# A change to a kernel

A Trainium2 kernel in raw Bass for eight cores. Each change is traced through the code before it is run; then its result is given, and at the end why.

## The inputs

From the reference program:

~~~python
D_MODEL = 1024
BATCH = 4
SEQ = 4096
DEPTH = 1
ATTN_HEADS = 4
ATTN_HEAD_DIM = 64
ATTN_WIDTH = ATTN_HEADS * 2 * ATTN_HEAD_DIM
CONV_WIDTH = D_MODEL // 2
CONV_K = 3
Q_BLOCK = 128
NORM_EPS = 1e-6
LAMBDA_PARAM_STD = 0.1
IN_SPLITS = (
    ATTN_WIDTH,
    ATTN_WIDTH,
    ATTN_WIDTH,
    ATTN_WIDTH,
    CONV_WIDTH,
    CONV_WIDTH,
    CONV_WIDTH,
    CONV_WIDTH,
    D_MODEL,
    D_MODEL,
)
IN_COLS = sum(IN_SPLITS)
kernel_name = "hybrid_diffattn_shortconv_gated_merge"
def setup_inputs(seed: int = 0) -> dict:
    key = jax.random.key(seed)
    ks = jax.random.split(key, 16)
    f32 = jnp.float32
    nrm = lambda k, shape, s: jax.random.normal(k, shape, f32) * s
    return {
        "x": nrm(ks[0], (BATCH, SEQ, D_MODEL), 1.0),
        "w_in": nrm(ks[1], (DEPTH, D_MODEL, IN_COLS), D_MODEL ** -0.5),
        "lambda_q1": nrm(ks[2], (DEPTH, ATTN_HEAD_DIM), LAMBDA_PARAM_STD),
        "lambda_k1": nrm(ks[3], (DEPTH, ATTN_HEAD_DIM), LAMBDA_PARAM_STD),
        "lambda_q2": nrm(ks[4], (DEPTH, ATTN_HEAD_DIM), LAMBDA_PARAM_STD),
        "lambda_k2": nrm(ks[5], (DEPTH, ATTN_HEAD_DIM), LAMBDA_PARAM_STD),
        "subln_gain": 1.0 + nrm(ks[6], (DEPTH, 2 * ATTN_HEAD_DIM), 0.02),
        "conv_w": nrm(ks[7], (DEPTH, CONV_K, CONV_WIDTH), CONV_K ** -0.5),
        "w_attn_o": nrm(ks[8], (DEPTH, ATTN_WIDTH, D_MODEL), ATTN_WIDTH ** -0.5),
        "w_conv_o": nrm(ks[9], (DEPTH, CONV_WIDTH, D_MODEL), CONV_WIDTH ** -0.5),
        "b_merge": nrm(ks[10], (DEPTH, 2 * D_MODEL), 0.01),
        "w_out": nrm(ks[11], (DEPTH, D_MODEL, D_MODEL), D_MODEL ** -0.5),
        "g_pre": 1.0 + nrm(ks[12], (DEPTH, D_MODEL), 0.02),
        "g_post": 1.0 + nrm(ks[13], (DEPTH, D_MODEL), 0.02),
    }
~~~

## The kernel

This version passes the check below. Parts that the changes do not touch are left out, as marked.

~~~python
import contextlib
import math
import ml_dtypes
import numpy as np
import concourse.bass as bass
import concourse.mybir as mybir
from concourse.bass_utils import run_bass_kernel_spmd
F32 = mybir.dt.float32
BF16 = mybir.dt.bfloat16
AF = mybir.ActivationFunctionType
ALU = mybir.AluOpType
D = 1024
KC = 8
NT = 4096
NOWN = 2048
NB = 16
EPS = 1e-6
LAM_INIT = 0.8 - 0.6 * math.exp(-0.3 * 0)
SLOPES = [2.0 ** (-8.0 * (i + 1) / 4) for i in range(4)]
# ... lines 20 to 34 stand in the diff
BACKLOG = 3.5
AHEAD_MAX = 0.5
CONV_LAG = 1
TAP_RANK = 5
# ... lines 39 to 50 stand in the diff
    def diag(dl, place=None):
        return [(4 * s + dl, [(qb, qb if place is None else place) for qb in range(dl, 4)], True)]
# ... lines 53 to 59 left out
GROUPS = [(s, h) for one, two in ((3, 0), (2, 1)) for h in range(4) for s in (one, two)]
S_ORDER = [3, 0, 2, 1]
UNITS = []
# ... lines 63 to 66 left out
NG = len(GROUPS)
PIECES = [(n, kds) for n in range(NU) for kds in PIECE_KDS]
# ... lines 69 to 71 left out
    return sum(len(cols) for _, cols, _ in UNITS[n][3])
def exp_calls(p):
    n, kds = PIECES[p]
    _, s, h, segs, _, _ = UNITS[n]
# ... lines 76 to 91 stand in the diff
    for j, cols, dg in segs:
        for k, (qb, cb) in enumerate(cols):
# ... lines 94 to 100 left out
def width(k):
    return 32 if k == NSTAT - 1 else 128 * len(STAT[k])
def deal_blocks():
    order = {"pe": [], "act": [], "dve": [], "pool": []}
    clock = {"pe": 0.0, "act": 0.0, "dve": 0.0, "pool": 0.0}
    lag = {"pe": 0.3, "act": 0.25, "dve": 0.25, "pool": 0.3}
# ... lines 107 to 122 stand in the diff
        end[item] = clock[eng] + lag[eng]
    def when(*items):
        t = 0.0
        for it in items:
            if it not in end:
                return None
# ... lines 129 to 136 stand in the diff
        def offer(rank, item, cost, *need):
            t = when(*need)
# ... lines 139 to 152 stand in the diff
                    t = when(block_in(n))
                    if t is not None:
# ... lines 155 to 210 stand in the diff
            assert now < 1000.0
            continue
        t, rank, item, cost = min(ready, key=lambda c: c[1])
        did(eng, item, cost)
        kind = item[0]
        if kind == "part":
            step[item[1]] += 1
            if item[2] == 3:
                value = item[1] + 1
        elif kind == "value":
            value += 1
        elif kind == "tile":
            tiles.append(item[1])
        else:
# ... lines 225 to 232 stand in the diff
    for h in range(1, 4):
        out += [("k", 1, 3, h)] + [("k", 0, t, h) for t in range(4)] + [("q", 0, t, h) for t in S_ORDER]
# ... lines 235 to 243 left out
def deal():
    order = {"pe": [], "act": [], "dve": [], "pool": []}
    clock = {"pe": 0.0, "act": 0.0, "dve": 0.0, "pool": 0.0}
    lag = {"pe": 0.22, "act": 0.13, "dve": 0.13, "pool": 0.15}
    end = {}
    def did(eng, item, cost):
        order[eng].append(item)
        clock[eng] += cost
        end[item] = clock[eng] + lag[eng]
# ... lines 253 to 267 left out
    nx = {"qk": 0, "av": 0, "exp": 0, "z": 0, "tr": 0, "mask": 0, "comb": 0, "w": 0, "conv": 0}
# ... lines 269 to 313 left out
    while True:
# ... lines 315 to 317 left out
        eng = min(clock, key=lambda k: (clock[k], k))
        now = clock[eng]
        cands = []
# ... lines 321 to 439 left out
        if eng == "act":
# ... lines 441 to 462 left out
            if not ready:
                times = [c[0] for c in cands]
                clock["act"] = max(now + 0.02, min(times + [now + 0.3]))
                continue
            ready.sort(key=lambda c: c[1])
            item = ready[0][2]
            if item[0] == "exp":
                nx["exp"] += 1
                did("act", item, sum(0.117 + (a1 - a0) * (c1 - c0) * 128 / 1200.0 for a0, a1, c0, c1, _ in exp_calls(item[1])))
                n = PIECES[item[1]][0]
                if n in MASKED and item[1] == PIECES_OF[n][-1]:
                    vec.append(("mask", n))
            elif item[0] == "copy_a":
                raws.pop(0)
                did("act", item, 0.45)
# ... lines 478 to 481 left out
        if eng == "dve":
            for item in vec:
                kind = item[0]
                rank = 5
# ... lines 486 to 595 left out
        for item in pool_q:
# ... lines 597 to 612 left out
        item, cost = ready[0][1:]
# ... lines 614 to 622 left out
        self.engine = engine
        self.seen = {}
    def wait_ge(self, sem, value):
        if self.seen.get(id(sem), 0) < value:
            self.seen[id(sem)] = value
            self.engine.wait_ge(sem, value)
def build_program():
    nc = bass.Bass("TRN2", target_bir_lowering=False)
    def din(name, shape, dt=F32):
        return nc.dram_tensor(name, list(shape), dt, kind="ExternalInput").ap()
    x_perm = din("x_perm", [NT, D])
# ... lines 634 to 656 left out
    for item in order["pe"]:
        if item[0] in ("av", "avm"):
# ... lines 659 to 669 left out
    with contextlib.ExitStack() as st:
        K = 1024
        ARENA_BYTES = 212736
        arena = st.enter_context(nc.sbuf_tensor("arena", [128, ARENA_BYTES // 2], BF16))
        psum = st.enter_context(nc.psum_tensor("psum", [128, 8, 512], F32))
        def reg(off, nbytes, dt):
            assert off + nbytes <= ARENA_BYTES, (off, nbytes)
            a = arena[:, off // 2:(off + nbytes) // 2]
            return a.bitcast(F32) if dt == F32 else a
        def bank(b):
            return psum[:, b, :]
# ... lines 681 to 683 left out
        def take(n):
            nonlocal o
            r = o
            o += (n + 63) // 64 * 64
            return r
        identb = reg(take(256), 256, BF16)
        mask = reg(take(1024), 1024, BF16).rearrange("p (a q) -> p a q", a=4)
        fsc = reg(take(64), 32, F32)
# ... lines 692 to 694 left out
        small = reg(take(512), 512, F32)
        cw = reg(take(48), 48, F32)
        bm = reg(take(64), 64, F32)
        stats = reg(take(1024), 1024, F32)
# ... lines 699 to 705 stand in the diff
        assert g_off + 4160 <= 9 * K + 512
        assert o <= 9 * K + 512, o
        o = 9 * K + 512
        hTo = reg(take(32 * K), 32 * K, BF16).rearrange("p (a b) -> p a b", a=KC)
        hTh = reg(take(512), 512, BF16).rearrange("p (a b) -> p a b", a=KC)
        v_off = take(33280)
        V = reg(v_off, 33280, BF16).rearrange("p (j h e) -> p j h e", j=32, h=4)
        kt_off = take(32 * K)
        KT = [reg(kt_off + h * 8 * K, 8 * K, BF16) for h in range(4)]
# ... lines 715 to 717 left out
        pt_off = take(12 * K)
# ... lines 719 to 724 left out
        PT = [reg(a, 4 * K, BF16).rearrange("p (a q) -> p a q", a=4) for a in (pt_off, pt_off + 4 * K, pt_off + 8 * K, spare_off)[:NPT]]
        late_ring = [take(2 * K), take(2 * K)]
        r0 = o
        take(20 * K)
        hTp = [reg(take(8 * K), 8 * K, BF16).rearrange("p (a b) -> p a b", a=KC) for _ in range(2)]
# ... lines 730 to 742 stand in the diff
        o = r0
        ring = [reg(a, 2 * K, BF16).rearrange("p (a b) -> p a b", a=KC) for a in [take(2 * K) for _ in range(4)] + late_ring]
# ... lines 745 to 761 left out
        ostage = [reg(a, 4 * K, F32) for a in (wz_off, wz_off + 4 * K, sz_off, spare_off)]
# ... lines 763 to 768 stand in the diff
        S_E2 = small[:, 7:8]
        S_NLAM = small[:, 8:9]
        S_NEGH = small[:, 12:16]
        S_R = [small[:, 16 + 8 * i:24 + 8 * i] for i in range(2)]
        S_L = [small[:, 32 + 8 * i:40 + 8 * i] for i in range(2)]
        S_LL = [small[:, 48 + 8 * i:56 + 8 * i] for i in range(2)]
# ... lines 775 to 786 stand in the diff
        d_wk = [sem(f"wk_landed{h}") for h in range(4)]
# ... lines 788 to 793 left out
        d_xres = [sem(f"xres_landed{b}") for b in range(NOS)]
# ... lines 795 to 807 stand in the diff
        s_normed = sem("columns_normed")
        s_vmm = sem("values_summed")
        s_v = sem("values_stored")
        s_kqmm = sem("keys_summed")
        s_kq = sem("keys_stored")
# ... lines 813 to 854 left out
        def x_source(n):
            kd, i = BLOCKS[n]
# ... lines 857 to 869 stand in the diff
            if what == "k":
                c0 = (kd * 4 + t) * 512
                return KT[h][:, c0:c0 + 512]
            return QT[h][:, t * 512:(t + 1) * 512]
# ... lines 874 to 881 left out
        def partner_keys_used(t):
            return max(k for k, x in enumerate(KQ_EARLY) if x[0] == "k" and x[1:3] == (1, t)) + 1
        def sync_program(engine):
# ... lines 885 to 903 stand in the diff
            engine.dma_start(out=cw, in_=cw_d).then_inc(d_const, 16)
            engine.dma_start(out=bm, in_=bm_d).then_inc(d_const, 16)
            engine.dma_start(out=gainb, in_=gsub.partition_broadcast(128)).then_inc(d_const, 16)
# ... lines 907 to 912 stand in the diff
                if n < NB:
                    if n >= NOS:
                        sp.wait_ge(s_oadd, n - NOS + 1)
                    engine.dma_start(out=xres[n % NOS], in_=x_perm[OUT[n] * 128:(OUT[n] + 1) * 128, :]).then_inc(d_xres[n % NOS], 16)
            sp.wait_ge(s_cgate, 16)
            sp.wait_ge(s_out, NSIDE)
            for n in range(NOS):
                residual(n)
            for n in range(NB - 1):
                sp.wait_ge(s_oadd, n + 1)
                engine.dma_start(out=out_own[OUT[n] * 128:(OUT[n] + 1) * 128, :], in_=ostage[n % NOS]).then_inc(d_out[n % NOS], 16)
                residual(n + NOS)
            sp.wait_ge(s_tail, 4)
            i = OUT[NB - 1]
            engine.dma_start(out=out_own[i * 128:(i + 1) * 128, 0:512], in_=ostage[(NB - 1) % NOS][:, 0:512]).then_inc(d_last[0], 16)
            for b in range(NOS):
                sp.wait_ge(d_out[b], 16 * len(range(b, NB - 1, NOS)))
            sp.wait_ge(d_last[0], 16)
# ... lines 931 to 956 stand in the diff
                kd, i = BLOCKS[n]
# ... lines 958 to 960 left out
                for kc in steps:
                    pe.wait_ge(d_wv[kc // 2], 16)
                    h = hTo[:, kc, i * 128:(i + 1) * 128] if kd == 0 else hTp[(i // 4) % 2][:, kc, (i % 4) * 128:(i % 4 + 1) * 128]
                    mm = engine.matmul(bank(value_bank(n)), lhsT=h, rhs=wv[kc // 2][:, kc % 2, :], start=(kc == 0), stop=(kc == KC - 1))
                if kc == KC - 1:
                    mm.then_inc(s_vmm, 1)
            def kq_step(what, kd, t, h, bk, kc):
                if (what, h) in KQ_RING and (what, kd, t, h) in KQ_LATE:
                    w = ring[KQ_RING[what, h]]
                else:
                    w = wk[h] if what == "k" else wq[h]
                rhs = hTo[:, kc, t * 512:(t + 1) * 512] if kd == 0 else hTp[t % 2][:, kc, :]
# ... lines 973 to 995 stand in the diff
                block_ready(n)
            pe.wait_ge(s_v, 2 * NB)
            pe.wait_ge(s_kq, len(KQ_EARLY))
            def scores(p):
                n, kds = PIECES[p]
                _, s, h, segs, _, _ = UNITS[n]
                for what, kd, t, hh in KQ_LATE:
                    if hh == h and (what == "k" or t == s):
                        pe.wait_ge(s_out, side_at["kq", what, kd, t, hh] + 1)
# ... lines 1005 to 1134 left out
            for n in range(NB):
# ... lines 1136 to 1143 left out
                for half in range(2):
                    for j in range(KC):
                        mm = engine.matmul(bank(b0 + half), lhsT=yT[:, j, i * 128:(i + 1) * 128], rhs=wo[:, j, half * 512:(half + 1) * 512],
                                           start=(j == 0), stop=(j == KC - 1))
                    mm.then_inc(s_omm, 1)
# ... lines 1149 to 1186 stand in the diff
            def exponentials(p):
                n = PIECES[p][0]
# ... lines 1189 to 1197 stand in the diff
                slot = tanh_slot(x)
# ... lines 1199 to 1230 left out
            for n in range(NB - 1):
                b0 = 2 * (n % 4)
                act.wait_ge(s_omm, 2 * n + 2)
                engine.activation(out=junkf.rearrange("p (a n) -> p a n", a=2), in_=psum[:, b0:b0 + 2, :], func=AF.Square,
                                  accum_out=ssf[:, n:n + 1]).then_inc(s_osq, 1)
# ... lines 1236 to 1239 left out
            for half in range(2):
                act.wait_ge(s_omm, 2 * n + half + 1)
                engine.activation(out=junkf[:, half * 512:half * 512 + 512], in_=bank(b0 + half), func=AF.Square,
                                  accum_out=ssf[:, n + half:n + half + 1]).then_inc(s_osq, 1)
            act.wait_ge(s_tail, 3)
            out_root(n)
            act.wait_ge(s_tail, 5)
            i = OUT[n]
# ... lines 1248 to 1294 stand in the diff
                    store_values(item[1])
                if item == ("store", NBLK - 5):
                    ve.wait_ge(d_const, 112)
                    engine.scalar_tensor_tensor(out=lam_t[:, 0:64], in0=lamt[:, 0:64], scalar=1.0, in1=lamt[:, 64:128],
                                                op0=ALU.mult, op1=ALU.mult, accum_out=S_S1).then_inc(s_lamsum, 1)
                    engine.scalar_tensor_tensor(out=lam_t[:, 64:128], in0=lamt[:, 128:192], scalar=1.0, in1=lamt[:, 192:256],
                                                op0=ALU.mult, op1=ALU.mult, accum_out=S_S2).then_inc(s_lamsum, 1)
                    engine.tensor_scalar(out=gainb, in0=gainb, scalar1=float(0.5 * (1.0 - LAM_INIT)), scalar2=None,
                                         op0=ALU.mult).then_inc(s_scaled, 1)
# ... lines 1304 to 1497 left out
            for half in range(2):
                cols = slice(half * 512, half * 512 + 512)
                engine.scalar_tensor_tensor(out=ostage[b][:, cols], in0=ostage[b][:, cols], scalar=rsf[:, n:n + 1], in1=xres[b][:, cols],
                                            op0=ALU.mult, op1=ALU.add).then_inc(s_tail, 1)
        def gpsimd_program(engine):
            po = Once(engine)
# ... lines 1504 to 1547 stand in the diff
                src = w_y[src[1]] if isinstance(src, tuple) else w_chunk[src]
# ... lines 1549 to 1551 left out
            po.wait_ge(s_vmm, 2 * NB)
# ... lines 1553 to 1657 left out
        hi = bf(f)
        lo = bf(f - hi.astype(np.float32))
        per_r.append((mask, f.reshape(128, 8), np.ascontiguousarray(np.stack([hi, lo], axis=3).reshape(128, 16))))
# ... lines 1661 to 1664 left out
        x_perm = np.ascontiguousarray(np.concatenate([xb[r::2], xb[1 - r::2]], axis=0).reshape(NT, D))
# ... lines 1666 to 1672 left out
        in_maps.append(dict(x_perm=x_perm, x_turn=x_turn, x_halo=x_halo, mask=per_r[r][0], fsc=per_r[r][1], fone=per_r[r][2],
                            **shared))
# ... lines 1675 to 1681 left out
~~~

## The check

Each version is built for the chip and then run in the instruction-level simulator with its race detector on. The run must end, and the outputs must be finite and agree with the reference within bounds. A version can fail by a data race, a semaphore race, a deadlock, NaN or inf, wrong values, a read of memory that it has not written, or a refusal by the build. The simulator fills memory that was never written with NaN and refuses most reads of bytes that still belong to an earlier tile. The race detector takes semaphore waits and drains, with what follows from them, as order. Queue order serves between TensorE's matmuls and transposes, except in the row-tile case below; on another engine it does not order a compute instruction's write after an earlier compute instruction's read, whatever the distance. It also counts as data races, when nothing orders them, two engines on one PSUM bank and 32-partition quadrant, reads included; two matmuls from different row tiles of one tiling mode into one bank and quadrant; and two Pool instructions in which different Q7 cores both read or both write the same 16 partitions, the cores being counted from each operand's start partition. A wait on an engine's compute instruction covers its earlier compute instructions. Most reads of SBUF or PSUM bytes last written under another tensor's name are refused, padding included.

## Change 1, to the kernel above

~~~diff
--- before.py
+++ after.py
@@ -20,15 +20,15 @@
 NPT = 4
 NZ = 2
 NR = 6
-NX = 10
+NX = 8
+NTOK = 2
 NOS = 4
 FIRST = 4
-FULL = 4
-SINGLE = 12
+SINGLE = 8
 EARLY_TILES = 30
-X_AT = (4.4, 7.0, 10.0, 14.0, 18.0, 21.0, 24.5, 28.0, 31.5, 35.0)
-WEIGHT_AT = {"v": (9.0, 11.5, 14.0, 16.5), "k": (20.0, 23.0, 26.5, 30.0), "q": (33.5, 37.0)}
-RECIPROCAL = 0.0045
+X_AT = (4.6, 9.0, 12.0, 14.5, 19.5, 23.0, 26.5, 30.0)
+TOKENS_AT = (38.0, 40.0)
+WEIGHT_AT = {"v": (9.0, 13.5, 16.0, 18.0), "k": (21.5, 25.0, 28.5, 32.0), "q": (34.0, 38.0)}
 PIECE_KDS = ((0,), (1,))
 Z_AHEAD = 0
 PACE = 0.05
@@ -39,12 +39,26 @@
 JOIN_LEAD = 0.35
 BLOCKS = []
 for t_ in range(4):
-    BLOCKS += [(0, 4 * t_ + d_) for d_ in range(4)] + [(1, 4 * t_ + d_) for d_ in range(4)]
+    BLOCKS += [(1, 4 * t_ + d_) for d_ in range(4)] + [(0, 4 * t_ + d_) for d_ in range(4)]
 BLOCKS.append((2, 0))
 NBLK = len(BLOCKS)
-STAT = [[n] for n in range(SINGLE)] + [[n, n + 1] for n in range(SINGLE, NBLK - 1, 2)] + [[NBLK - 1]]
+OWN = [n for n in range(NBLK) if BLOCKS[n][0] != 1]
+PARTNER = [n for n in range(NBLK) if BLOCKS[n][0] == 1]
+BY_TOKENS = PARTNER[FIRST:]
+HALVED = [n for n in range(NBLK) if n not in BY_TOKENS]
+STAT = [[n] for n in HALVED if n < SINGLE]
+for n_ in HALVED[len(STAT):-1:2]:
+    STAT.append([n_, n_ + 1])
+STAT.append([NBLK - 1])
 STAT_OF = {n: k for k, blocks in enumerate(STAT) for n in blocks}
 NSTAT = len(STAT)
+RAW = [[n] for n in PARTNER[:FIRST]] + [PARTNER[k:k + 2] for k in range(FIRST, len(PARTNER), 2)]
+RAW_OF = {n: k for k, blocks in enumerate(RAW) for n in blocks}
+NORM_COUNT, normed_ = {}, 0
+for k_ in range(FIRST, NSTAT):
+    normed_ += KC
+    for n_ in STAT[k_]:
+        NORM_COUNT[n_] = normed_
 def group_units(s):
     def full(j):
         return [(j, [(qb, qb) for qb in range(4)], False)]
@@ -76,16 +90,14 @@
     at = {}
     for j, cols, _ in segs:
         for qb, cb in cols:
-            at[cb] = float(SLOPES[h] * 256.0 * (j - (4 * s + qb if h == 0 else 4 * s + 1.5)))
+            at[cb] = (float(SLOPES[h] * 256.0 * (j - (4 * s + qb if h == 0 else 4 * s + 1.5))), j if kds == (1,) else None)
     runs = []
     for cb in sorted(at):
         if runs and runs[-1][1] == cb and runs[-1][2] == at[cb]:
             runs[-1][1] = cb + 1
         else:
             runs.append([cb, cb + 1, at[cb]])
-    if len(runs) == 1:
-        return [(2 * kd, 2 * kd + 2, *runs[0]) for kd in kds]
-    return [(2 * kds[0], 2 * kds[-1] + 2, *r_) for r_ in runs]
+    return [(2 * kds[0], 2 * kds[-1] + 2, c0, c1, *b) for c0, c1, b in runs]
 def av_list(n, kds, masked):
     _, s, h, segs, first, _ = UNITS[n]
     order = []
@@ -107,16 +119,18 @@
     end = {}
     for n in range(NX):
         end["x", n] = X_AT[n]
-    nx = {"square": 0, "hi": FULL, "root": 0, "lo": FULL, "norm": 0, "store": 0, "sum": 0, "tree": FULL, "copy": 0}
+    for r in range(NTOK):
+        end["tokens", BY_TOKENS[r]] = TOKENS_AT[r]
+    nx = {"square": 0, "raw": 0, "token": 0, "troot": 0, "root": 0, "norm": FIRST, "scale": 0, "store": 0, "spread": 0, "tree": 0, "copy": 0}
     step = {n: 0 for n in range(FIRST)}
-    must = [("k", 0, 0, 0)]
+    must = []
     for t in range(4):
-        must += [("k", 0, t, 0)] * (t > 0) + [("q", 0, t, 0)] + [("k", 1, t, h) for h in range(4) if t < 3 or h == 0]
+        must += [("k", 1, t, h) for h in range(4) if t < 3 or h == 0] + [("k", 0, t, 0), ("q", 0, t, 0)]
     more = [x for t in range(4) for x in [("k", 0, t, h) for h in range(1, 4)] + [("q", 0, t, 1)]]
     tiles = []
     value = 0
     def chunk(x):
-        return 2 * x[2] + x[1]
+        return 2 * x[2] + 1 - x[1]
     def did(eng, item, cost):
         order[eng].append(item)
         clock[eng] = round(clock[eng] + cost, 6)
@@ -129,8 +143,15 @@
             t = max(t, end[it])
         return t
     def block_in(n):
-        return ("norm", STAT_OF[n])
-    while nx["norm"] < NSTAT or value < NBLK - 1 or len(tiles) < EARLY_TILES or nx["copy"] < len(tiles) or nx["store"] < NBLK - 1:
+        return ("raw", RAW_OF[n]) if n in RAW_OF else ("norm", STAT_OF[n])
+    free, loaded = {}, [NX]
+    def next_x(n):
+        free[n + NX] = clock[eng] + lag[eng] + 3.5
+        while loaded[0] < NBLK and loaded[0] in free:
+            end["x", loaded[0]] = max(end["x", loaded[0] - 1] + 2.0, free[loaded[0]])
+            loaded[0] += 1
+    while (nx["norm"] < NSTAT or value < NBLK - 1 or len(tiles) < EARLY_TILES or nx["copy"] < len(tiles) or nx["store"] < NBLK - 1
+           or nx["raw"] < len(RAW)):
         eng = min(clock, key=lambda k: (clock[k], k))
         now = clock[eng]
         cands = []
@@ -139,14 +160,11 @@
             if t is not None:
                 cands.append((t, rank, item, cost))
         if eng == "pe":
-            mm = 0.2158 * (2 if now < 13.0 else 1)
-            k = nx["sum"]
+            mm = 0.2158 * (2 if now < 16.0 else 1)
+            k = nx["spread"]
             if k < NSTAT:
-                need = [("root", k - 2)] if k >= 2 else []
-                if k < FULL:
-                    offer(0, ("sum", k), 8 * mm, ("square", k), *need)
-                else:
-                    offer(0, ("sum", k), width(k) / 1200.0 + 0.1, ("lo", k), *need)
+                need = [("root" if k - 2 < FIRST else "norm", k - 2)] if k >= 2 else []
+                offer(0, ("spread", k), 0.6 if k < FIRST else width(k) / 600.0 + 0.1, *[("tree", n) for n in STAT[k]], *need)
             for n in range(FIRST):
                 q = step[n]
                 if q < 4 and all(step[m] > q or (m > n and step[m] >= 0) for m in range(n)):
@@ -155,56 +173,67 @@
                         cands.append((max(t, WEIGHT_AT["v"][q]), 1 + n, ("part", n, q), 2 * mm))
             n = value
             if FIRST <= n < NBLK - 1:
-                offer(10 * STAT_OF[n // 4 * 4] + 8, ("value", n), 8 * mm + 0.05, block_in(n), ("store", n - 2))
+                offer(40 * (n // 4) + 8, ("value", n), 8 * mm + 0.05, block_in(n), ("store", n - 2))
             if value >= FIRST and len(tiles) < EARLY_TILES:
                 for rank, x in [(0, x) for x in must if x not in tiles] + [(1000, x) for x in more if x not in tiles]:
                     c = chunk(x)
                     need = [block_in(n) for n in range(4 * c, 4 * c + 4)]
                     if len(tiles) >= 4:
                         need.append(("copy", len(tiles) - 4))
-                    else:
+                    elif len(tiles) >= 2:
                         need.append(("store", FIRST - 1))
                     left = EARLY_TILES - len(tiles) - sum(1 for y in must if y not in tiles)
                     t = when(*need)
                     if t is not None and (rank == 0 or left > 0):
-                        cands.append((max(t, WEIGHT_AT[x[0]][x[3]]), rank + 10 * STAT_OF[4 * c] + 9, ("tile", x), 8 * mm + 0.05))
+                        cands.append((max(t, WEIGHT_AT[x[0]][x[3]]), rank + 40 * c + 9, ("tile", x), 8 * mm + 0.05))
         elif eng == "act":
-            n = nx["square"]
-            if n < NBLK:
-                need = [("x", n)]
-                if n >= 2:
-                    need.append(("sum", n - 2) if n - 2 < FULL else ("tree", n - 2))
-                offer(2, ("square", n), 1.01 if n < NBLK - 1 else 0.4, *need)
-            k = nx["hi"]
-            if k < NSTAT:
-                offer(1, ("hi", k), 0.11 + width(k) / 1200.0, ("tree", STAT[k][-1]), ("sum", k - 2))
             k = nx["root"]
             if k < NSTAT:
-                offer(0, ("root", k), 0.11 + width(k) / 1200.0, ("sum", k), *([("norm", k - 2)] if k >= 2 else []))
+                offer(0, ("root", k), 0.3 if k < FIRST else 0.21 + width(k) / 1200.0, ("spread", k), *([("norm", k - 2)] if k >= FIRST + 2 else []))
             k = nx["copy"]
             if k < len(tiles):
-                offer(1.5, ("copy", k), 0.54, ("tile", tiles[k]))
+                offer(1, ("copy", k), 0.55, ("tile", tiles[k]))
+            k = nx["raw"]
+            if k < len(RAW):
+                need = [("x", n) for n in RAW[k]]
+                i = BLOCKS[RAW[k][0]][1]
+                if i >= 8:
+                    t2 = i // 4 - 2
+                    need += [("value", n) if n >= FIRST else ("part", n, 3) for n in range(8 * t2, 8 * t2 + 4)]
+                    need += [("tile", x) for x in must if x[0:3] == ("k", 1, t2)]
+                offer(3 + 10 * RAW[k][0], ("raw", k), KC * (0.15 + 128 * len(RAW[k]) / 1200.0), *need)
+            n = nx["square"]
+            if n < len(HALVED):
+                need = [("x", HALVED[n])]
+                if n >= 2:
+                    need.append(("tree", HALVED[n - 2]))
+                offer(2 + 10 * HALVED[n] - 40 * (n >= FIRST), ("square", HALVED[n]), 1.06 if HALVED[n] < NBLK - 1 else 0.4, *need)
+            n = nx["troot"]
+            if n < len(BY_TOKENS):
+                offer(0.5, ("troot", BY_TOKENS[n]), 0.3, ("token", BY_TOKENS[n]))
+            n = nx["token"]
+            if n < len(BY_TOKENS):
+                offer(4 + 10 * BY_TOKENS[n], ("token", BY_TOKENS[n]), 1.06, ("tokens", BY_TOKENS[n]))
         elif eng == "dve":
-            k = nx["lo"]
-            if k < NSTAT:
-                offer(0, ("lo", k), 0.13 + width(k) / 960.0, ("hi", k), ("sum", k - 2))
+            n = nx["scale"]
+            if n < len(PARTNER):
+                m = PARTNER[n]
+                offer(0, ("scale", m), 0.45, ("root", STAT_OF[m]) if m in STAT_OF else ("troot", m))
             n = nx["store"]
             if n < NBLK - 1:
-                offer(1, ("store", n), 0.72, ("part", n, 3) if n < FIRST else ("value", n))
+                need = [("scale", n)] if n in RAW_OF else []
+                offer(1, ("store", n), 0.72, ("part", n, 3) if n < FIRST else ("value", n), *need)
             k = nx["norm"]
             if k < NSTAT:
-                need = [("root", k)]
-                kd, i = BLOCKS[STAT[k][0]]
-                if kd == 1 and i >= 8:
-                    t2 = i // 4 - 2
-                    need += [("value", n) if n >= FIRST else ("part", n, 3) for n in range(8 * t2 + 4, 8 * t2 + 8)]
-                    need += [("tile", x) for x in must if x[0:3] == ("k", 1, t2)]
-                offer(2, ("norm", k), 0.2 + width(k) * RECIPROCAL + KC * (0.062 + width(k) / 960.0), *need)
+                offer(2, ("norm", k), 0.2 + width(k) * 0.0073 + KC * (0.13 + width(k) / 960.0), ("root", k))
         else:
             n = nx["tree"]
-            if n < NBLK:
-                k = STAT_OF[n]
-                offer(0, ("tree", n), 2.6 if n < NBLK - 1 else 1.0, ("square", n), *([("lo", k - 4)] if k >= FULL + 4 else []))
+            if n < len(HALVED):
+                need = [("square", HALVED[n])]
+                k = STAT_OF[HALVED[n]]
+                if k >= 4:
+                    need.append(("spread", k - 4))
+                offer(0, ("tree", HALVED[n]), 2.7 if HALVED[n] < NBLK - 1 else 1.0, *need)
         ready = [c for c in cands if c[0] <= now]
         if not ready:
             clock[eng] = round(max(now + 0.02, min([c[0] for c in cands] + [now + 0.3])), 6)
@@ -225,8 +254,14 @@
             nx[kind] += 1
         if kind == "norm":
             for n in STAT[item[1]]:
-                if n + NX < NBLK:
-                    end["x", n + NX] = max(end["x", n + NX - 1] + 1.9, end[item] + 3.5)
+                next_x(n)
+        elif kind == "raw":
+            for n in RAW[item[1]]:
+                next_x(n)
+        elif kind == "token":
+            r = nx["token"] - 1 + NTOK
+            if r < len(BY_TOKENS):
+                end["tokens", BY_TOKENS[r]] = max(end["tokens", BY_TOKENS[r - 1]] + 2.0, end[item] + 3.5)
     return order, tiles
 def late_tiles(early):
     out = []
@@ -699,7 +734,7 @@
         hpair = reg(take(128), 128, F32).rearrange("p (b n) -> p b n", b=NB)
         hcc = reg(take(128), 128, F32)
         gcol = reg(take(64), 32, F32)
-        onesb = reg(take(256), 256, BF16)
+        take(256)
         g_off = take(4 * K)
         gpost = reg(g_off, 4 * K, F32)
         raw = reg(g_off, 4160, F32).rearrange("p (m q e) -> p m q e", m=2, q=4)
@@ -730,13 +765,12 @@
         wk = [reg(take(2 * K), 2 * K, BF16).rearrange("p (a b) -> p a b", a=KC) for _ in range(4)]
         wq = [reg(take(2 * K), 2 * K, BF16).rearrange("p (a b) -> p a b", a=KC) for _ in range(2)]
         wv = [reg(take(2 * K), 2 * K, BF16).rearrange("p (a b) -> p a b", a=2) for _ in range(4)]
-        xr = reg(pt_off, 40 * K, F32).rearrange("p (n a b) -> p n a b", n=NX, a=KC)
+        xr = reg(pt_off, 32 * K, F32).rearrange("p (n a b) -> p n a b", n=NX, a=KC)
+        xtok = [reg(pt_off + (32 + 4 * i) * K, 4 * K, F32) for i in range(NTOK)]
         assert pt_off + 40 * K <= r0 + 13 * K
         squares = [reg(qt_off + (2 + i) * 4 * K, 4 * K, F32) for i in range(2)]
         sums = [reg(kt_off + a, K, F32) for a in (15 * K, 23 * K, 31 * K, 11 * K)]
         roots = [reg(r0 + (15 + i) * K, K, F32) for i in range(2)]
-        rms = [reg(r0 + (17 + i) * K, K, F32) for i in range(2)]
-        sum_hi, sum_lo = [[reg(take(512), 512, BF16) for _ in range(2)] for _ in range(2)]
         lam_t = reg(r0 + 19 * K + 512, 512, F32)
         onesf = reg(r0 + 19 * K, 512, F32)
         assert o <= ARENA_BYTES, o
@@ -763,6 +797,7 @@
         xres = [reg(side_off + i * 4 * K, 4 * K, F32) for i in range(NOS)]
         junkf = reg(pt_off, 2 * K, BF16)
         S_EPSD = small[:, 0:1]
+        S_EPS64 = small[:, 1:2]
         S_S1 = small[:, 4:5]
         S_S2 = small[:, 5:6]
         S_E1 = small[:, 6:7]
@@ -775,12 +810,17 @@
         S_SS = [small[:, 64 + 4 * i:68 + 4 * i] for i in range(2)]
         S_MS = [small[:, 72 + 4 * i:76 + 4 * i] for i in range(2)]
         S_RS = [small[:, 80 + 4 * i:84 + 4 * i] for i in range(2)]
+        ssp = stats[:, 0:16]
+        sdp = stats[:, 16:32]
+        rk = stats[:, 32:48]
+        fscn = stats[:, 48:112]
         ssf = stats[:, 120:152]
         sdf = stats[:, 152:168]
         rsf = stats[:, 168:184]
         def sem(name):
             return st.enter_context(nc.semaphore("s_" + name))
         d_x = [sem(f"x_landed{b}") for b in range(NX)]
+        d_xtok = [sem(f"tokens_landed{i}") for i in range(NTOK)]
         d_gcol = sem("gain_landed")
         d_fsc = sem("fsc_landed")
         d_wv = [sem(f"wv_landed{q}") for q in range(4)]
@@ -795,13 +835,15 @@
         d_out = [sem(f"out_stored{b}") for b in range(NOS)]
         d_last = [sem(f"last_stored{b}") for b in range(2)]
         s_eps = sem("eps_set")
-        s_onesb = sem("ones_set")
         s_onesf = sem("wide_ones_set")
         s_square = sem("block_squared")
         s_level = sem("square_sums_halved")
         s_sum = sem("square_sums")
-        s_hi = sem("sums_rounded")
-        s_lo = sem("sums_rest")
+        s_raw = sem("columns_gained")
+        s_token = sem("tokens_squared")
+        s_troot = sem("token_roots")
+        s_rk = sem("token_reciprocals")
+        s_scale = sem("token_scales")
         s_sqmm = sem("sums_spread")
         s_root = sem("sums_root")
         s_recip = sem("sums_reciprocal")
@@ -857,13 +899,14 @@
             return x_halo if kd == 2 else x_turn[kd * 16 + i]
         def tokens_of(n):
             return 32 if BLOCKS[n][0] == 2 else 128
-        def normed(n):
-            return KC * (STAT_OF[n] + 1)
-        def wait_sums(queue, n):
-            if n < FULL:
-                queue.wait_ge(s_sqmm, n + 1)
+        def wait_block(queue, n):
+            if n in RAW_OF:
+                queue.wait_ge(s_raw, KC * (RAW_OF[n] + 1))
             else:
-                queue.wait_ge(s_sum, n - FULL + 1)
+                queue.wait_ge(s_normed, NORM_COUNT[n])
+        def value_scale(n):
+            kd, i = BLOCKS[n]
+            return fscn[:, 4 * i:4 * i + 4] if kd == 1 else fsc[:, 0:4]
         def x_landed(n):
             return 16 * (n // NX + 1)
         def kq_dst(what, kd, t, h):
@@ -885,19 +928,32 @@
             sp = Once(engine)
             def x_load(n):
                 if n >= NX:
-                    sp.wait_ge(s_normed, normed(n - NX))
+                    wait_block(sp, n - NX)
+                    if n - NX in HALVED:
+                        sp.wait_ge(s_square, HALVED.index(n - NX) + 1)
                 w = KC * tokens_of(n)
                 engine.dma_start(out=xr[:, n % NX, :, :].rearrange("p a b -> p (a b)")[:, 0:w], in_=x_source(n)).then_inc(d_x[n % NX], 16)
+            def token_load(n):
+                r = BY_TOKENS.index(n)
+                i = BLOCKS[n][1]
+                if r >= NTOK:
+                    sp.wait_ge(s_token, r - NTOK + 1)
+                engine.dma_start(out=xtok[r % NTOK], in_=x_perm[NOWN + i * 128:NOWN + (i + 1) * 128, :]).then_inc(d_xtok[r % NTOK], 16)
             x_load(0)
             engine.dma_start(out=gcol, in_=gpre_d).then_inc(d_gcol, 16)
             engine.dma_start(out=fsc, in_=fsc_d).then_inc(d_fsc, 16)
             x_load(1)
+            sp.wait_ge(d_wv[0], 16)
             x_load(2)
-            sp.wait_ge(d_wv[0], 16)
             x_load(3)
             sp.wait_ge(d_wv[2], 16)
-            for n in range(4, NX):
-                x_load(n)
+            x_load(4)
+            sp.wait_ge(d_wk[0], 16)
+            x_load(5)
+            sp.wait_ge(d_wk[1], 16)
+            x_load(6)
+            sp.wait_ge(d_wk[2], 16)
+            x_load(7)
             engine.dma_start(out=fone, in_=fone_d).then_inc(d_const, 16)
             engine.dma_start(out=mask, in_=mask_d.rearrange("p (a q) -> p a q", a=4)).then_inc(d_const, 16)
             engine.dma_start(out=lamt, in_=lamv.partition_broadcast(128)).then_inc(d_const, 16)
@@ -907,6 +963,8 @@
             engine.dma_start(out=identb, in_=identb_d).then_inc(d_const, 16)
             for n in range(NX, NBLK):
                 x_load(n)
+                if n in BY_TOKENS:
+                    token_load(n)
             sp.wait_ge(s_comb, 4 * NG)
             engine.dma_start(out=gpost, in_=gpost_d.partition_broadcast(128)).then_inc(d_gpost, 16)
             def residual(n):
@@ -931,26 +989,21 @@
             sp.wait_ge(d_last[1], 16)
         def tensor_program(engine):
             pe = Once(engine)
-            def sums_of_block(n):
-                pe.wait_ge(s_onesf, 1)
-                pe.wait_ge(s_square, n + 1)
-                if n >= 2:
-                    pe.wait_ge(s_root, n - 1)
-                for kc in range(KC):
-                    mm = engine.matmul(bank(n % 2)[:, 0:128], lhsT=onesf, rhs=squares[n % 2][:, kc * 128:(kc + 1) * 128],
-                                       start=(kc == 0), stop=(kc == KC - 1))
-                mm.then_inc(s_sqmm, 1)
             def sums_spread(k):
                 w = sum(tokens_of(n) for n in STAT[k])
-                pe.wait_ge(s_onesb, 1)
-                pe.wait_ge(s_hi, k - FULL + 1)
-                pe.wait_ge(s_lo, k - FULL + 1)
-                if k >= 2:
+                pe.wait_ge(s_onesf, 1)
+                pe.wait_ge(s_sum, HALVED.index(STAT[k][-1]) + 1)
+                if k >= FIRST + 2:
+                    pe.wait_ge(s_normed, KC * (k - 1 - FIRST))
+                elif k >= 2:
                     pe.wait_ge(s_root, k - 1)
-                engine.matmul(bank(k % 2)[:, 0:w], lhsT=onesb, rhs=sum_hi[k % 2][:, 0:w], start=True, stop=False)
-                engine.matmul(bank(k % 2)[:, 0:w], lhsT=onesb, rhs=sum_lo[k % 2][:, 0:w], start=False, stop=True).then_inc(s_sqmm, 1)
+                if k < FIRST:
+                    mm = engine.matmul(bank(k % 2)[:, 0:1], lhsT=sums[k % 4][:, 0:128], rhs=onesf[:, 0:1], start=True, stop=True)
+                else:
+                    mm = engine.matmul(bank(k % 2)[:, 0:w], lhsT=onesf, rhs=sums[k % 4][:, 0:w], start=True, stop=True)
+                mm.then_inc(s_sqmm, 1)
             def block_ready(n):
-                pe.wait_ge(s_normed, normed(n))
+                wait_block(pe, n)
             def value_bank(n):
                 return 2 + n if n < FIRST else 2 + n % 2
             def values(n, steps=range(KC)):
@@ -973,23 +1026,23 @@
                 return engine.matmul(bank(bk), lhsT=w[:, kc, :], rhs=rhs, start=(kc == 0), stop=(kc == KC - 1))
             tile = 0
             for item in BLOCK_ORDER["pe"]:
-                if item[0] == "sum":
-                    (sums_of_block if item[1] < FULL else sums_spread)(item[1])
+                if item[0] == "spread":
+                    sums_spread(item[1])
                 elif item[0] == "part":
                     values(item[1], range(2 * item[2], 2 * item[2] + 2))
                 elif item[0] == "value":
                     values(item[1])
                 else:
                     what, kd, t, h = item[1]
-                    if tile < 4:
+                    if 2 <= tile < 4:
                         pe.wait_ge(s_v, FIRST)
                     if tile >= 4:
                         pe.wait_ge(s_kq, tile - 3)
                     pe.wait_ge((d_wk if what == "k" else d_wq)[h], 16)
-                    for b in range(8 * t + 4 * kd, 8 * t + 4 * kd + 4):
+                    for b in range(8 * t + 4 - 4 * kd, 8 * t + 8 - 4 * kd):
                         block_ready(b)
                     for kc in range(KC):
-                        mm = kq_step(what, kd, t, h, 4 + tile % 4, kc)
+                        mm = kq_step(what, kd, t, h, 4 + (tile + 2) % 4, kc)
                     mm.then_inc(s_kqmm, 1)
                     tile += 1
             for n in range(NBLK):
@@ -1149,38 +1202,61 @@
         def scalar_program(engine):
             act = Once(engine)
             def square(n):
-                if n >= NBLK:
-                    return
                 w = KC * tokens_of(n)
+                r = HALVED.index(n)
                 act.wait_ge(d_x[n % NX], x_landed(n))
-                if n >= 2:
-                    wait_sums(act, n - 2)
-                engine.activation(out=squares[n % 2][:, 0:w], in_=xr[:, n % NX, :, :].rearrange("p a b -> p (a b)")[:, 0:w],
+                if r >= 2:
+                    act.wait_ge(s_sum, r - 1)
+                engine.activation(out=squares[r % 2][:, 0:w], in_=xr[:, n % NX, :, :].rearrange("p a b -> p (a b)")[:, 0:w],
                                   func=AF.Square).then_inc(s_square, 1)
-            def round_sums(k):
-                w = sum(tokens_of(n) for n in STAT[k])
-                wait_sums(act, STAT[k][-1])
-                act.wait_ge(s_sqmm, k - 1)
-                engine.copy(out=sum_hi[k % 2][:, 0:w], in_=sums[k % 4][:, 0:w]).then_inc(s_hi, 1)
+            def gain_columns(k):
+                n0, nb = RAW[k][0], len(RAW[k])
+                i = BLOCKS[n0][1]
+                act.wait_ge(d_gcol, 16)
+                for n in RAW[k]:
+                    act.wait_ge(d_x[n % NX], x_landed(n))
+                if i >= 8:
+                    act.wait_ge(s_kqmm, partner_keys_used(i // 4 - 2))
+                    act.wait_ge(s_vmm, 8 * (i // 4 - 2) + 4)
+                for kc in range(KC):
+                    dst = hTp[(i // 4) % 2][:, kc, (i % 4) * 128:(i % 4 + nb) * 128].rearrange("p (a b) -> p a b", b=128)
+                    engine.activation(out=dst, in_=xr[:, n0 % NX:n0 % NX + nb, kc, :], func=AF.Copy, scale=gcol[:, kc:kc + 1]).then_inc(s_raw, 1)
+            def square_tokens(n):
+                r, i = BY_TOKENS.index(n), BLOCKS[n][1]
+                act.wait_ge(d_xtok[r % NTOK], 16 * (r // NTOK + 1))
+                engine.activation(out=xtok[r % NTOK], in_=xtok[r % NTOK], func=AF.Square, accum_out=ssp[:, i:i + 1]).then_inc(s_token, 1)
+            def token_root(n):
+                r, i = BY_TOKENS.index(n), BLOCKS[n][1]
+                act.wait_ge(s_eps, 3)
+                act.wait_ge(s_token, r + 1)
+                engine.activation(out=sdp[:, i:i + 1], in_=ssp[:, i:i + 1], func=AF.Sqrt, bias=S_EPS64, scale=64.0 / D).then_inc(s_troot, 1)
             def root(k):
                 w = sum(tokens_of(n) for n in STAT[k])
-                act.wait_ge(s_eps, 1)
+                act.wait_ge(s_eps, 3)
                 act.wait_ge(s_sqmm, k + 1)
-                if k >= 2:
-                    act.wait_ge(s_recip, k - 1)
+                if k < FIRST:
+                    i = BLOCKS[STAT[k][0]][1]
+                    engine.activation(out=sdp[:, i:i + 1], in_=bank(k % 2)[:, 0:1], func=AF.Sqrt, bias=S_EPS64, scale=64.0 / D).then_inc(s_root, 1)
+                    return
+                if k >= FIRST + 2:
+                    act.wait_ge(s_recip, k - 1 - FIRST)
                 engine.activation(out=roots[k % 2][:, 0:w], in_=bank(k % 2)[:, 0:w], func=AF.Sqrt, bias=S_EPSD, scale=1.0 / D).then_inc(s_root, 1)
             for item in BLOCK_ORDER["act"]:
                 if item[0] == "square":
                     square(item[1])
-                elif item[0] == "hi":
-                    round_sums(item[1])
+                elif item[0] == "raw":
+                    gain_columns(item[1])
+                elif item[0] == "token":
+                    square_tokens(item[1])
+                elif item[0] == "troot":
+                    token_root(item[1])
                 elif item[0] == "root":
                     root(item[1])
                 else:
                     tile = item[1]
                     what, kd, t, h = KQ_EARLY[tile]
                     act.wait_ge(s_kqmm, tile + 1)
-                    engine.copy(out=kq_dst(what, kd, t, h), in_=bank(4 + tile % 4)).then_inc(s_kq, 1)
+                    engine.copy(out=kq_dst(what, kd, t, h), in_=bank(4 + (tile + 2) % 4)).then_inc(s_kq, 1)
             act.wait_ge(s_lamsum, 2)
             engine.activation(out=S_E1, in_=S_S1, func=AF.Exp).then_inc(s_lamexp, 1)
             engine.activation(out=S_E2, in_=S_S2, func=AF.Exp).then_inc(s_lamexp, 1)
@@ -1189,9 +1265,9 @@
                 act.wait_ge(s_score, p + 1)
                 if n >= NPT:
                     act.wait_ge(s_av, unit_rank[n - NPT])
-                for a0, a1, c0, c1, bias in exp_calls(p):
+                for a0, a1, c0, c1, bias, j in exp_calls(p):
                     ins = engine.activation(out=PT[n % NPT][:, a0:a1, c0 * 128:c1 * 128], in_=psum[:, a0:a1, c0 * 128:c1 * 128],
-                                            func=AF.Exp, bias=bias, scale=0.125)
+                                            func=AF.Exp, bias=bias, scale=0.125 if j is None else rk[:, j:j + 1])
                 ins.then_inc(s_prob, 1)
             def side_tanh(i):
                 x = SIDES[i]
@@ -1248,47 +1324,48 @@
             engine.dma_start(out=out_own[i * 128:(i + 1) * 128, 512:1024], in_=ostage[n % NOS][:, 512:1024]).then_inc(d_last[1], 16)
         def vector_program(engine):
             ve = Once(engine)
-            def rest_of_sums(k):
-                w = sum(tokens_of(n) for n in STAT[k])
-                ve.wait_ge(s_hi, k - FULL + 1)
-                ve.wait_ge(s_sqmm, k - 1)
-                engine.tensor_tensor(out=sum_lo[k % 2][:, 0:w], in0=sums[k % 4][:, 0:w], in1=sum_hi[k % 2][:, 0:w], op=ALU.subtract).then_inc(s_lo, 1)
             def norm(k):
                 w = sum(tokens_of(n) for n in STAT[k])
-                nt, n0 = tokens_of(STAT[k][0]), STAT[k][0]
+                n0 = STAT[k][0]
                 kd, i = BLOCKS[n0]
                 ve.wait_ge(s_root, k + 1)
-                engine.reciprocal(out=rms[k % 2][:, 0:w], in_=roots[k % 2][:, 0:w]).then_inc(s_recip, 1)
-                ve.wait_ge(s_recip, k + 1)
+                rms = bank(k % 2)[:, 256:256 + w]
+                engine.reciprocal(out=rms, in_=roots[k % 2][:, 0:w]).then_inc(s_recip, 1)
+                ve.wait_ge(s_recip, k + 1 - FIRST)
                 ve.wait_ge(d_gcol, 16)
-                if kd == 1 and i >= 8:
-                    ve.wait_ge(s_kqmm, partner_keys_used(i // 4 - 2))
-                    ve.wait_ge(s_vmm, 8 * (i // 4 - 2) + 8)
                 for kc in range(KC):
-                    if kd == 0:
-                        dst = hTo[:, kc, i * 128:i * 128 + w]
-                    elif kd == 1:
-                        dst = hTp[(i // 4) % 2][:, kc, (i % 4) * 128:(i % 4) * 128 + w]
-                    else:
-                        dst = hTh[:, kc, :]
                     if kd == 2:
+                        dst, in1 = hTh[:, kc, :], rms
                         src = xr[:, n0 % NX, :, :].rearrange("p a b -> p (a b)")[:, kc * 32:kc * 32 + 32]
                     else:
+                        dst = hTo[:, kc, i * 128:i * 128 + w].rearrange("p (a b) -> p a b", b=128)
                         src = xr[:, n0 % NX:n0 % NX + len(STAT[k]), kc, :]
-                        dst = dst.rearrange("p (a b) -> p a b", b=128)
-                    in1 = rms[k % 2][:, 0:w] if kd == 2 else rms[k % 2][:, 0:w].rearrange("p (a b) -> p a b", b=128)
+                        in1 = rms.rearrange("p (a b) -> p a b", b=128)
                     engine.scalar_tensor_tensor(out=dst, in0=src, scalar=gcol[:, kc:kc + 1], in1=in1, op0=ALU.mult,
                                                 op1=ALU.mult).then_inc(s_normed, 1)
+            def scale_tokens(n):
+                r, i = PARTNER.index(n), BLOCKS[n][1]
+                if r < FIRST:
+                    ve.wait_ge(s_root, r + 1)
+                else:
+                    ve.wait_ge(s_troot, r - FIRST + 1)
+                engine.reciprocal(out=rk[:, i:i + 1], in_=sdp[:, i:i + 1]).then_inc(s_rk, 1)
+                ve.wait_ge(s_rk, r + 1)
+                ve.wait_ge(d_fsc, 16)
+                engine.tensor_scalar(out=value_scale(n), in0=fsc[:, 4:8], scalar1=rk[:, i:i + 1], scalar2=8.0, op0=ALU.mult,
+                                     op1=ALU.mult).then_inc(s_scale, 1)
             def store_values(n):
                 kd, i = BLOCKS[n]
                 ve.wait_ge(d_fsc, 16)
                 ve.wait_ge(s_vmm, n + 1)
-                fb = fsc[:, kd * 4:kd * 4 + 4].unsqueeze(2).broadcast_to([128, 4, 128])
+                if kd == 1:
+                    ve.wait_ge(s_scale, PARTNER.index(n) + 1)
+                fb = value_scale(n).unsqueeze(2).broadcast_to([128, 4, 128])
                 engine.tensor_tensor(out=V[:, kd * 16 + i, :, 0:128], in0=bank(2 + n if n < FIRST else 2 + n % 2).rearrange("p (h e) -> p h e", h=4), in1=fb,
                                      op=ALU.mult).then_inc(s_v, 1)
             for item in BLOCK_ORDER["dve"]:
-                if item[0] == "lo":
-                    rest_of_sums(item[1])
+                if item[0] == "scale":
+                    scale_tokens(item[1])
                 elif item[0] == "norm":
                     norm(item[1])
                 else:
@@ -1504,44 +1581,48 @@
             engine.memset(S_EPSD, EPS).then_inc(s_eps, 1)
             engine.memset(S_NEGH, -0.5).then_inc(s_eps, 1)
             engine.memset(onesf, 1.0).then_inc(s_onesf, 1)
-            engine.memset(onesb, 1.0).then_inc(s_onesb, 1)
+            engine.memset(S_EPS64, 64.0 * EPS).then_inc(s_eps, 1)
             po.wait_ge(d_x[0], 16)
             for q in range(4):
                 engine.dma_start(out=wv[q], in_=w_wide[0][:, q * 1024:(q + 1) * 1024].rearrange("p (a b) -> p a b", a=2)).then_inc(d_wv[q], 16)
             def halve_squares(n):
                 w = tokens_of(n)
-                sq = squares[n % 2]
+                r = HALVED.index(n)
+                sq = squares[r % 2]
                 k = STAT_OF[n]
                 c0 = 128 * (n - STAT[k][0])
-                n0 = n - FULL
-                po.wait_ge(s_square, n + 1)
+                po.wait_ge(s_square, r + 1)
                 engine.tensor_tensor(out=sq[:, 0:4 * w], in0=sq[:, 0:4 * w], in1=sq[:, 4 * w:8 * w], op=ALU.add).then_inc(s_level, 1)
-                po.wait_ge(s_level, 2 * n0 + 1)
+                po.wait_ge(s_level, 2 * r + 1)
                 engine.tensor_tensor(out=sq[:, 0:2 * w], in0=sq[:, 0:2 * w], in1=sq[:, 2 * w:4 * w], op=ALU.add).then_inc(s_level, 1)
-                po.wait_ge(s_level, 2 * n0 + 2)
-                if k >= FULL + 4:
-                    po.wait_ge(s_lo, k - FULL - 3)
+                po.wait_ge(s_level, 2 * r + 2)
+                if k >= 4:
+                    po.wait_ge(s_sqmm, k - 3)
                 engine.tensor_tensor(out=sums[k % 4][:, c0:c0 + w], in0=sq[:, 0:w], in1=sq[:, w:2 * w], op=ALU.add).then_inc(s_sum, 1)
             def key_weight(h):
                 engine.dma_start(out=wk[h], in_=w_chunk[4 + h].rearrange("p (a b) -> p a b", a=KC)).then_inc(d_wk[h], 16)
             def query_weight(h):
                 engine.dma_start(out=wq[h], in_=w_chunk[h].rearrange("p (a b) -> p a b", a=KC)).then_inc(d_wq[h], 16)
-            key_weight(0)
-            for n in range(FULL, NBLK):
-                if n < FULL + 3:
-                    po.wait_ge(d_x[n], 16)
-                    key_weight(n - FULL + 1)
-                elif n < FULL + 5:
-                    po.wait_ge(d_x[n], 16)
-                    query_weight(n - FULL - 3)
+            for r, n in enumerate(HALVED):
+                if r in (2, 3):
+                    po.wait_ge(d_wv[2 * r - 3], 16)
+                    key_weight(r - 2)
+                elif r in (4, 5):
+                    po.wait_ge(d_wk[r - 4], 16)
+                    key_weight(r - 2)
+                elif r in (6, 7):
+                    po.wait_ge(d_wk[r - 4], 16)
+                    query_weight(r - 6)
                 halve_squares(n)
-                if n == 12:
+                if r == 10:
                     po.wait_ge(d_const, 112)
                     for kd in range(2):
                         engine.tensor_copy(out=V[:, kd * 16:kd * 16 + 16, :, 128:130],
                                            in_=fone[:, kd * 8:kd * 8 + 8].rearrange("p (h e) -> p h e", h=4).unsqueeze(1).broadcast_to(
                                                [128, 16, 4, 2])).then_inc(s_ones, 1)
-            po.wait_ge(s_normed, KC * NSTAT)
+            po.wait_ge(s_raw, KC * len(RAW))
+            po.wait_ge(s_token, len(BY_TOKENS))
+            po.wait_ge(s_normed, KC * (NSTAT - FIRST))
             engine.dma_start(out=wz, in_=w_wide[1].rearrange("p (a b) -> p a b", a=KC)).then_inc(d_wz, 16)
             def weight(w):
                 src = w_order[w]
~~~

### Trace

1. Hunks in order.
 - Constants: `NX` 10→8, `NTOK = 2`, new arrival times.
 - `BLOCKS` puts partner blocks first; new lists `HALVED`, `BY_TOKENS`, `RAW`, `NORM_COUNT`.
 - `exp_calls` yields a sixth field, the key block `j`.
 - `deal_blocks` gets the kinds spread, raw, token, troot and scale, and loses sum, hi and lo.
 - SBUF: `onesb`, `rms`, `sum_hi` and `sum_lo` go; `xr` shrinks to 32K; `xtok`, `S_EPS64`, `ssp`, `sdp`, `rk` and `fscn` arrive, with their semaphores.
 - SP: `x_load` waits change and `token_load` is interleaved.
 - PE: `sums_spread` uses fp32 ones; tile banks become `4 + (tile + 2) % 4`.
 - ACT: `gain_columns`, `square_tokens`, `token_root`, and `rk` as the exp scale.
 - DVE: `norm` keeps its reciprocal in PSUM; `scale_tokens` is new.
 - Pool: halving runs over `HALVED`; weight-load waits move.

2. Lists by hand. Partner blocks are n = 0..3, 8..11, 16..19, 24..27. `BY_TOKENS` is 8..11, 16..19, 24..27 (12). `HALVED` is 0..7, 12..15, 20..23, 28..32 (21). `STAT` is eight singles, six pairs and [32], so `NSTAT` is 15. `RAW` has 10 entries. Pairs start at slots 0, 2, 4, 6 modulo 8, so no pair wraps in `xr`.

3. Does the reciprocal in PSUM collide with PE or ACT? `rms = bank(k % 2)[:, 256:256 + w]`, w ≤ 256, stays inside the 512 fp32 columns. For k ≥ 6, `sums_spread(k)` waits for s_normed KC*(k-5), which is all norms through k-2. For k = 6 that is 8, norm 4. Root k follows s_sqmm k+1 and norm follows s_root k+1, so ACT has left the bank. The multiply has one PSUM tensor input, which the Trainium skill's PSUM page permits, and the fp32 write is legal. Closed.

4. First spreads: k < 4 uses `lhsT=sums[k % 4][:, 0:128]`, `rhs=onesf[:, 0:1]`, giving a [128,1] token sum. Spreads 4 and 5 wait s_root 3 and 4, covering roots 2 and 3, which last read those banks. Pool rewrites `sums[0]` at k = 4 after s_sqmm 1. `roots` slot reuse at k = 6 waits s_recip 1, the reciprocal of k = 4. Each count agrees.

5. Tile banks: tiles 0 and 1 use 6 and 7, which no value block uses; tiles 2 and 3 use 4 and 5 and wait `s_v` FIRST. Tile 4 returns to bank 6 after s_kq 1. Closed.

6. `hTp` reuse: for i ≥ 8, `gain_columns` waits the key tiles of chunk t-2 and s_vmm 8*(t-2)+4. At t = 2 that is 4, the values of blocks 0..3. An x slot refill waits s_raw or s_normed, plus s_square for halved blocks, so both readers are covered.

7. Start-up waits between SP and Pool: x5 needs d_wk[0], issued at r = 2 after blocks 0 and 1; x6 needs d_wk[1], issued at r = 3; x7 needs d_wk[2], issued at r = 4 after blocks 0..3. Nothing circular there.

8. SP's steady loop: `x_load(n)` then `if n in BY_TOKENS: token_load(n)`. Real order: x8, tok8 (r=0), x9, tok9 (r=1), x10, tok10 (r=2, waits s_token 1), x11, tok11 (r=3, waits s_token 2), x12. Thus x12 is issued only after ACT has completed `square_tokens(8)` and `square_tokens(9)`. Does ACT's order keep those two ahead of the first use of x12?

9. That order is fixed by `deal_blocks`. There `next_x` gives `end["x", n] = max(end["x", n - 1] + 2.0, free[n])`, with no term for token loads, so the model lacks the dependency of step 8. Ranks on ACT: square n is `2 + 10 * HALVED[n] - 40 * (n >= FIRST)`; token is `4 + 10 * BY_TOKENS[n]`. Square 12 ranks 2+120-40 = 82. Token 8 ranks 84, token 9 ranks 94.

10. Model times. x0..x7 come from `X_AT`, the last at 30.0. Raw 0..3 cost about 2.05 each and squares 0..3 cost 1.06, so raw 3, whose x lands at 14.5, ends near 19 and free[11] is about 22. Hence x8 = 32, x9 = 34, x10 = 36, x11 = 38. For x12, free[12] is the end of norm 4 plus 3.5. x4 lands at 19.5, square near 20.6, tree near 23.6, spread and root near 25, norm cost 0.2+0.93+2.1 ≈ 3.2, so about 28.5, and free[12] about 32. Several microseconds of slack remain, so end["x", 12] = 40.0.

11. The other needs of square 12: it is the ninth in `HALVED`, so squares 0..7 must be dealt (x7 at 30.0) and ("tree", 6) done (x6 at 26.5, tree near 31). Both are met before 40, so square 12 becomes ready at 40.0.

12. Token 9 becomes ready at `TOKENS_AT[1]` = 40.0, never sooner. At any ACT decision with now ≥ 40, square 12 and token 9 are both ready and `min(ready, key=lambda c: c[1])` takes rank 82 before 94. Token 8, ready at 38.0, may go earlier, but token 9 cannot. ACT's list therefore has square 12 ahead of token 9.

13. On the machine: ACT, a strict FIFO by the Trainium skill's TensorE page, reaches `square(12)`, waiting d_x[4] ≥ 16*(12//8+1) = 32. Only x4 has landed in slot 4, giving 16. x12's load stands behind `token_load(11)` on SP, waiting s_token ≥ 2. s_token is at most 1, because `square_tokens(9)` stands behind `square(12)` on ACT. Neither moves. The tokens of block 9 may already be in `xtok[1]`, which does not help.

14. Is a similar check for raw [10,11] harmless? It needs x11, behind tok10, which needs token 8. Its model time is 38.0 and rank 103, against 38.0 and rank 84 for token 8, so token 8 goes first. Only the own-block squares, with their minus 40, cross.

15. Other new operands: `scale=rk[:, j:j + 1]` is fp32 per partition of the key block, and `S_EPS64` is covered by s_eps 3. `fscn` 48:112 ends before `ssf` at 120. No earlier fault appears in these.

16. Weighing: the ACT and SP cycle follows from fixed list order, not timing of the run, and is met at block 12, early in the kernel. The only softness is the hand-computed model time, with about 8 µs of slack. The forecast is a deadlock.

Verdict before the run: it deadlocks (chance of passing: 7 in 100).

### Result

The version was refused by the build.

~~~text
ValueError: too many values to unpack (expected 5)
  line 1700, in _get_program: _NC_CACHE["nc"] = build_program()
  line 686, in build_program: order, SIDES, SIDE_BANK = deal()
  line 506, in deal: did("act", item, sum(0.117 + (a1 - a0) * (c1 - c0) * 128 / 1200.0 for a0, a1, c0, c1, _ in exp_calls(item[1])))
  line 506, in <genexpr>: did("act", item, sum(0.117 + (a1 - a0) * (c1 - c0) * 128 / 1200.0 for a0, a1, c0, c1, _ in exp_calls(item[1])))
~~~

## Trying a fix

The message says that `deal` unpacks five names from a longer tuple. Change 1 makes `at[cb]` the pair of bias and key block, and `return [(2 * kds[0], 2 * kds[-1] + 2, c0, c1, *b) for c0, c1, b in runs]` spreads it, so each call has six fields. `exponentials` takes six, but the cost sum in `deal` still names `a0, a1, c0, c1, _`. It needs a sixth name; the field itself must stay, since `exponentials` uses it for `rk`. The build stopped before the cycle of steps 8 to 13 could show. `deal_blocks` must therefore also learn that `x_load` stands behind `token_load` on SP, and a token load behind its own block's x load. Dealing with these needs keeps SP's program and the buffers as the change made them.

~~~diff
--- before.py
+++ after.py
@@ -146,9 +146,18 @@
         return ("raw", RAW_OF[n]) if n in RAW_OF else ("norm", STAT_OF[n])
     free, loaded = {}, [NX]
+    def refill():
+        while loaded[0] < NBLK and loaded[0] in free:
+            m = loaded[0]
+            r = sum(1 for b in BY_TOKENS if b < m) - 1 - NTOK
+            at = free[m]
+            if r >= 0:
+                if ("token", BY_TOKENS[r]) not in end:
+                    break
+                at = max(at, end["token", BY_TOKENS[r]] + 2.0)
+            end["x", m] = max(end["x", m - 1] + 2.0, at)
+            loaded[0] += 1
     def next_x(n):
         free[n + NX] = clock[eng] + lag[eng] + 3.5
-        while loaded[0] < NBLK and loaded[0] in free:
-            end["x", loaded[0]] = max(end["x", loaded[0] - 1] + 2.0, free[loaded[0]])
-            loaded[0] += 1
+        refill()
     while (nx["norm"] < NSTAT or value < NBLK - 1 or len(tiles) < EARLY_TILES or nx["copy"] < len(tiles) or nx["store"] < NBLK - 1
            or nx["raw"] < len(RAW)):
@@ -214,5 +223,5 @@
             n = nx["token"]
             if n < len(BY_TOKENS):
-                offer(4 + 10 * BY_TOKENS[n], ("token", BY_TOKENS[n]), 1.06, ("tokens", BY_TOKENS[n]))
+                offer(4 + 10 * BY_TOKENS[n], ("token", BY_TOKENS[n]), 1.06, ("tokens", BY_TOKENS[n]), ("x", BY_TOKENS[n]))
         elif eng == "dve":
             n = nx["scale"]
@@ -260,4 +269,5 @@
                 next_x(n)
         elif kind == "token":
+            refill()
             r = nx["token"] - 1 + NTOK
             if r < len(BY_TOKENS):
@@ -504,5 +514,5 @@
             if item[0] == "exp":
                 nx["exp"] += 1
-                did("act", item, sum(0.117 + (a1 - a0) * (c1 - c0) * 128 / 1200.0 for a0, a1, c0, c1, _ in exp_calls(item[1])))
+                did("act", item, sum(0.117 + (a1 - a0) * (c1 - c0) * 128 / 1200.0 for a0, a1, c0, c1, _, _ in exp_calls(item[1])))
                 n = PIECES[item[1]][0]
                 if n in MASKED and item[1] == PIECES_OF[n][-1]:
~~~

Six names fit the six fields. x12 now enters the model only after token 9 is dealt, so `square(12)` can no longer precede `square_tokens(9)`, and the later token loads are covered the same way. New needs could starve the dealing loop, but every one of them points to earlier blocks. The counts of steps 3 to 7 hold by hand. What remains is a left-out reader of `exp_calls` or of a removed name, and a race beyond these counts. Chance of passing: 77 in 100.

The patched version passed the check.

The run confirms that the patched version builds and meets the check in the simulator; it was not run on a chip. The sixth name cures the refusal. The `refill` hunks were not tested alone, so the cycle and its cure are unproven; they give up ACT orders that the model allowed before. Reordering SP's loads is another place. The forecast's "every one of them points to earlier blocks" is false: `("x", BY_TOKENS[n])` names the same block.

## Why change 1 failed

Python refuses to unpack a tuple into too few names, and it does so while the builder is still choosing the queue orders, so no program exists yet. Before the change the line was sound: the old returns, `2 * kd, 2 * kd + 2, *runs[0]` and the one with `*r_`, had 2 + 3 = 5 fields. The cost formula uses only `a0`, `a1`, `c0` and `c1`, so a spare name is enough there.

The trace in hindsight. Step 1 noted that "`exp_calls` yields a sixth field", yet no step searched for its callers. Of the uses of that field, step 15 looked only at the operand `scale=rk[:, j:j + 1]`, and it closed with "No earlier fault appears in these". The printed `deal()` holds its caller outside any hunk, and counting the names there would have shown the refusal.

Step 16's forecast of a deadlock, and the verdict on it, were wrong for this version: it ranked a run-time cycle first, although a build error precedes any run. The cycle of steps 8 to 13 was not run: the failing version stopped in the build, and the patched version also carries the new needs in `deal_blocks`. Its counts hold: `token_load(11)` waits for `s_token` 2, and `square(12)` needs 32 on `d_x[4]`. The ordering on ACT rests on estimated model times, so it is likely, not shown.

To carry over. When a change alters how many fields a helper returns, find every caller, those in the scheduling model included and those outside the diff's hunks too, and count the names that each unpacks. Do this before weighing any fault that needs a run.
